# A change to a kernel

A Trainium2 kernel in raw Bass. Each change is traced through the code before it is run; then its result is given, and at the end why.

## The inputs

From the reference program:

~~~python
D_MODEL = 1024
BATCH = 1
SEQ = 256
DEPTH = 1
CHUNK = 64
D_POOL = D_MODEL // 2
POOL_WINDOWS = (2, 4, 8, 16)
POOL_GROUPS = len(POOL_WINDOWS)
POOL_GROUP_DIM = D_POOL // POOL_GROUPS
D_CONV = D_MODEL // 2
CONV_WIDTH = 3
D_IN = D_POOL + 3 * D_CONV + 2 * D_MODEL
N_KEYS = 128
N_EXPERTS = N_KEYS * N_KEYS
PEER_HEADS = 8
PEER_QUERY_DIM = 256
PEER_HALF = PEER_QUERY_DIM // 2
PEER_TOPK = 16
PEER_TOKEN_BLOCK = 128
RMS_EPS = 1e-6
A_HEADS = 8
A_HEAD_DIM = 128
IDX_HEADS = 8
IDX_DIM = 64
TOPK_MAX = 256
Q_BLOCK = 128
REL_BUCKETS = 32
REL_MAX_DIST = 128
B_HEADS = 8
B_HEAD_DIM = D_MODEL // B_HEADS
B_CHUNK = 64
C_HEADS = 4
C_QK_DIM = 256
C_V_DIM = 512
C_CHUNK = 128
N_GROUPS = 4
EXPERTS_PER_GROUP = 8
N_EXPERTS_2 = N_GROUPS * EXPERTS_PER_GROUP
EXPERT_TOPK = 2
D_EXPERT = 512
EPS = 1e-6
A_WIDTH = A_HEADS * A_HEAD_DIM
B_WIDTH = B_HEADS * B_HEAD_DIM
C_QK_WIDTH = C_HEADS * C_QK_DIM
C_V_WIDTH = C_HEADS * C_V_DIM
N_IN = sum(IN_SPLITS)
_drawn_inputs = setup_inputs
def setup_inputs(seed=0):
    out = dict(first_inputs(seed))
    for name, value in second_inputs(seed + 1).items():
        if name != "x":
            out[name + "_2"] = value
    return out
def setup_inputs(seed=0):
    import zlib
    import numpy as np
    out = dict(_drawn_inputs(seed))
    spreads = {}
    factors = {'pool_scale': 2.871,
     'rel_bias_2': 2.79,
     'norm2_g_2': 3.129,
     'hgrn_norm_g_2': 8.0,
     'router_group_b_2': 8.0,
     'router_expert_b_2': 8.0}
    for name, (base, spread) in spreads.items():
        noise = np.random.default_rng([zlib.crc32(name.encode()), seed]).standard_normal(out[name].shape)
        drawn = base * np.exp(spread * noise) if base else spread * noise
        out[name] = jnp.asarray(drawn.astype(out[name].dtype))
    for name, factor in factors.items():
        out[name] = (out[name] * factor).astype(out[name].dtype)
    return out
~~~

## The kernel

This version passes the check below. Parts that the changes do not touch are left out, as marked.

~~~python
from collections import Counter
from contextlib import ExitStack
import numpy as np
import concourse.bass as bass
from concourse import mybir
F32 = mybir.dt.float32
F32R = mybir.dt.float32r
U32 = mybir.dt.uint32
I32 = mybir.dt.int32
ALU = mybir.AluOpType
ACT = mybir.ActivationFunctionType
AX = mybir.AxisListType
P = 128
# ... lines 14 to 20 stand in the diff
ATT_SCALE = float(128) ** -0.5
C_ID, C_IOTA = 0, 128
# ... lines 23 to 25 left out
def r3(ap, n):
    return ap.rearrange("p (a b) -> p a b", a=n)
def free_dims(ap, *dims):
    return bass.AP(tensor=ap.tensor, offset=ap.offset, ap=[list(ap.ap[0])] + [list(d) for d in dims])
class Sig:
    def __init__(self, sem):
        self.sem, self.n, self.seen = sem, 0, Counter()
    def up(self, ins, by=1):
        ins.then_inc(self.sem, by)
        self.n += by
        return ins
    def turn(self, who, times=1):
        self.seen[who] += times
        return self.sem, self.seen[who]
class Chain:
    def __init__(self, e, sem):
        self.e, self.sem, self.n = e, sem, 0
# ... lines 43 to 45 left out
        self.e.wait_ge(self.sem, self.n)
class Chunk:
# ... lines 48 to 54 stand in the diff
        self.lo_number = lo_number
        if view.ndim == 3:
            hi, lo = (t.rearrange("p (k n) -> p k n", k=view.shape[1]) for t in (hi, lo))
        self.hi, self.lo = hi, lo
class Weights:
    def __init__(self, ring, sem, tag):
        self.ring = ring
        self.landed = [sem(f"landed{i}{tag}") for i in range(len(ring))]
        self.hi = sem("hi" + tag)
        self.lo = {"V": sem("lo_v" + tag), "G": sem("lo_g" + tag)}
        self.ada = sem("ada" + tag)
        self.chunks, self.ada_steps, self.hi_count, self.lo_count = [], 0, 0, Counter()
        self.through = {}
    def chunk(self, src):
# ... lines 69 to 73 left out
    def raw(self, src):
        c = self.chunk(src)
        c.raw = True
        return c
    def ada_pair(self, src):
        pair = [self.chunk(s) for s in halves(src)]
        for c in pair:
            self.ada_steps += 4
            c.ada = self.ada_steps
        return pair
    def split(self, parts, bufs, srcs, engines, cut):
# ... lines 85 to 101 left out
class Splitting:
    def __init__(self, w, bufs):
        self.w, self.bufs, self.parts = w, bufs, []
        self.made, self.taken, self.through = Counter(), Counter(), {}
    def expect(self, srcs, engines, cut):
        self.w.split(self.parts, self.bufs, srcs, engines, cut)
    def scalar(self, e, upto):
        while self.made["act"] < min(upto, len(self.parts)):
            p = self.parts[self.made["act"]]
            self.made["act"] += 1
            if p is p.chunk.parts[0]:
                e.wait_ge(*self.w.ready(p.chunk))
            if p.n >= PARTS:
                e.wait_ge(*self.through[p.n - PARTS])
            e.activation(p.hi, p.view, ACT.Copy).then_inc(self.w.hi, 1)
    def lows(self, e, eng, upto):
        while self.made[eng] < min(upto, len(self.parts)):
            p = self.parts[self.made[eng]]
            self.made[eng] += 1
            if p.eng == eng:
                e.wait_ge(self.w.hi, p.number + 1)
                e.tensor_tensor(p.lo, p.view, p.hi.bitcast(F32), ALU.subtract).then_inc(self.w.lo[eng], 1)
    def take(self, e, who):
        self.taken[who] += 1
        upto = self.taken[who] - 1 + PARTS
        if who == "act":
            self.scalar(e, upto)
        elif who == "pe":
            p = self.parts[self.taken[who] - 1]
            e.wait_ge(self.w.lo[p.eng], p.lo_number + 1)
            return p
        else:
            self.lows(e, who, upto)
class Banks:
    def __init__(self, ps, sem, tag, usable=tuple(range(8))):
        self.ps, self.usable = ps, list(usable)
        self.made = sem("made" + tag)
        self.out = [sem(f"out{i}{tag}") for i in range(8)]
        self.uses, self.at, self.count, self.done, self.next = [0] * 8, {}, 0, {}, 0
    def claim(self, e, key):
        b = self.usable[self.next % len(self.usable)]
        self.next += 1
        if self.uses[b]:
            e.wait_ge(self.out[b], self.uses[b])
        self.at[key] = (b, self.uses[b])
        self.uses[b] += 1
        return self.ps[b]
    def told(self, ins, key):
        ins.then_inc(self.made, 1)
        self.count += 1
        self.done[key] = (self.made, self.count)
        return self.done[key]
    def ap(self, key):
        return self.ps[self.at[key][0]]
    def full(self, key):
        return self.done[key]
    def taken(self, key):
        b, use = self.at[key]
        return self.out[b], use + 1
    def emptied(self, ins, key):
        ins.then_inc(self.out[self.at[key][0]], 1)
        return ins
def halves(src):
    return [src[:, 0:HALF], src[:, HALF:2 * HALF]]
def pair(src, n):
    return [src[2 * n], src[2 * n + 1]]
# ... lines 168 to 174 left out
def lay_out(ctx, nc, a, out):
    m = Box()
    m.a_in, m.output = a, out
    m.tags = 0
    def sem(name):
        return ctx.enter_context(nc.semaphore("s_" + name))
    def sig(*names):
        for name in names:
            m.sigs[name] = Sig(sem(name))
    def sb(name, n, dt=F32):
        return ctx.enter_context(nc.sbuf_tensor(name, [P, n], dt))
# ... lines 186 to 193 stand in the diff
    m.cid = sb("cid", 144)
    m.st = sb("st", 104)
    m.ps = [ctx.enter_context(nc.psum_tensor(f"ps{i}", [P, 512], F32))[:, :] for i in range(8)]
# ... lines 197 to 199 left out
    m.ident, m.iota = m.cid[:, C_ID:C_ID + 128], m.cid[:, C_IOTA:C_IOTA + 16]
    m.w = Weights(ring, sem, "")
    m.b = Banks(m.ps, sem, "")
    m.own = {k: sem("own_" + k) for k in ("act", "dve", "dve2")}
    sig("d_x", "d_small", "d_const", "d_rr", "d_rb", "d_sk", "d_adab", "d_row0", "d_row1", "d_row2", "d_row3",
        "d_mod0", "d_mod1", "d_att", "d_lb", "d_rev", "d_hgrn", "d_ret", "d_moe", "d_out")
    sig("norm_sum", "norm_ms", "norm_root", "normed", "high", "ones", "stage_end", "silu_c")
# ... lines 207 to 215 stand in the diff
    s.cs, s.csg, m.one = m.st[:, 16:24], m.st[:, 24:32], m.st[:, 32:33]
    s.hT = (r3(ar(scope, 2048, F32R), 8), r3(ar(scope, 2048, F32R), 8))
# ... lines 218 to 223 left out
    s.zb, s.zv = (r3(ar(scope, 1024), 4) for _ in range(2))
    s.cy = s.zv
# ... lines 226 to 232 stand in the diff
        s.sp.expect(pair(a["w_in"], n), "G" if n in (0, 4) else "GV", "cols")
        s.ada.append(m.w.ada_pair(a["ada_w_2"][n]))
    s.sp.expect(pair(a["wbp"], 0), "GV", "wide")
    for n in range(6, 8):
        s.sp.expect(pair(a["w_in"], n), "GV", "cols")
        s.ada.append(m.w.ada_pair(a["ada_w_2"][n]))
    s.sp.expect(pair(a["wbc"], 0), "GV", "wide")
    s.wo = [[m.w.raw(src) for src in halves(a["w_out"][n])] for n in range(2)]
    scope.close()
# ... lines 242 to 277 stand in the diff
    s.hT = (r3(ar(scope, 2048, F32R), 8), r3(ar(scope, 2048, F32R), 8))
    s.mT = r3(ar(scope, 2048), 8)
# ... lines 280 to 286 stand in the diff
            s.sp.expect(pair(w2, n), eng, "cols")
    def n_(eng, *ns):
        for n in ns:
            s.sp.expect(pair(w2, n), eng, "rows")
    t_("V", 4), t_("G", 0, 1, 2, 3), n_("G", 5, 6), t_("G", 27), t_("GV", 28)
    s.wa = [m.w.raw(wa[n]) for n in range(4)]
    m.bias_at = s.sp.parts[0].chunk.n + RING
# ... lines 294 to 299 left out
    at, inner = Box(), ExitStack()
    m.att = at
    at.aq_f, at.ak_f = ar(inner, 2048), ar(inner, 2048)
    at.aq, at.ak = r3(at.aq_f, 8), r3(at.ak_f, 8)
    at.iq = r3(ar(inner, 1024), 4)
    at.ikE, at.ikO = ar(inner, 256), ar(inner, 256)
    at.iw = r3(ar(inner, 16), 2)
    at.bias = [r3(ar(inner, 8 * 128), 8), r3(ar(inner, 8 * 256), 8)]
    at.Ls = [ar(inner, 8 * 128), ar(inner, 8 * 256)]
    at.sc, at.sc2 = ([ar(inner, 128), ar(inner, 256)] for _ in range(2))
    at.m8, at.mx = ar(inner, 8), ar(inner, 48)
    first = ExitStack()
    at.wsm = ar(first, 8 * 136)
    at.wsh, at.wsl = ar(first, 8 * 136, F32R), ar(first, 8 * 136, F32R)
    at.flip, at.tri = ar(first, 128), ar(first, 128)
    first.close()
    at.av = r3(ar(inner, 2048), 2)
    inner.close()
    at.PT = [[r3(at.aq_f[:, 0:1024], 8), None], [r3(at.aq_f[:, 1024:2048], 8), r3(at.Ls[0], 8)]]
    sig("keys_zero", "small_hi", "small_lo", "causal", "logits", "att_exp", "att_p", "rows_ready")
    h, inner = Box(), ExitStack()
# ... lines 321 to 333 left out
    r, inner = Box(), ExitStack()
    m.rt = r
    r.cq, r.ck = ar(inner, 2048), ar(inner, 2048)
    r.ocT = r3(ar(inner, 16 * 256), 16)
    r.rt1, r.rt2 = ar(inner, 1024), ar(inner, 1024)
    r.at0, r.at1 = r3(ar(inner, 1024), 4), r3(ar(inner, 512), 4)
    r.cv = [r3(ar(inner, 1024), 2) for _ in range(2)]
    r.cg = [r3(ar(inner, 1024), 2) for _ in range(2)]
    r.oc = [r3(r.rt1, 2), r3(r.rt2, 2)]
    r.tab, r.cst = ar(inner, 1536), ar(inner, 40)
# ... lines 344 to 349 stand in the diff
    o.hT = r3(ar(scope, 2048), 8)
    o.xg = [r3(ar(scope, 1024), 8) for _ in range(2)]
# ... lines 352 to 354 left out
    o.sgb = [ar(scope, 512) for _ in range(2)]
    o.hge = [ar(scope, 512) for _ in range(2)]
# ... lines 357 to 365 left out
    last = [ring[(len(m.w.chunks) + i) % RING] for i in range(RING)]
    early, then = cqk + rest, oct_
    o.w = Weights(early + then + last, sem, "_e")
# ... lines 369 to 373 left out
    o.at = {(name, q): [o.w.raw(a[name][q, k]) for k in range(8)] for name, q in order}
# ... lines 375 to 386 left out
        ps = m.b.claim(e, sub(key, kp))
# ... lines 388 to 394 left out
    for half in range(2):
        ps = m.b.claim(e, sub(key, half))
# ... lines 397 to 409 left out
    ps = [m.b.claim(e, sub(key, tt)) for tt in range(2)]
    for q in range(4):
        p = sp.take(e, "pe")
        for tt in range(2):
# ... lines 414 to 433 left out
        ps = m.b.claim(e, (key, tt, n))
# ... lines 435 to 441 left out
def pe_ada(m, e, s, first, last, loads):
    def summed(n):
        ps = m.b.claim(e, ("mod", n))
        e.wait_ge(m.w.ada, s.ada[n - first][1].ada)
# ... lines 446 to 457 left out
def pour(steps, n=2):
    for _ in range(n):
        next(steps, None)
def pe_mixers1(m, e):
    s, b = m.s1, m.b
    e.wait_ge(m.ones.sem, 1)
    ada = pe_ada(m, e, s, 0, 8, (m.d_small.sem, 32))
# ... lines 465 to 468 left out
    for key in "pcbv":
        for _ in pe_cols(m, e, s.sp, key, s.hT):
            pour(ada)
    for br in range(2):
        part = 0
# ... lines 474 to 491 left out
        for q in range(4):
# ... lines 493 to 495 left out
            if br:
                pour(ada, 1)
    e.wait_ge(*m.merged.turn("pe"))
    for tt in range(2):
        pe_raw_out(m, e, "wo1", s.mT, s.wo, tt)
    pour(ada, 100)
def pe_retrieval(m, e):
    s, b = m.s2, m.b
# ... lines 504 to 546 stand in the diff
        ps, w = m.b.claim(e, (key, u)), r3(c.ap, 8)
# ... lines 548 to 552 left out
        m.w.through[c.n] = m.b.told(ins, (key, u))
def run(steps):
    for _ in steps:
        pass
# ... lines 557 to 565 left out
    for key, rows, cols in (("ik", 128, slice(0, 128)), ("iwT", 8, slice(128, 136))):
# ... lines 567 to 573 left out
    ps = b.claim(e, "iw")
# ... lines 575 to 579 left out
    for tt in range(2):
        n = 128 * (tt + 1)
        qs = slice(tt * 128, tt * 128 + 128)
        for hp in range(4):
# ... lines 584 to 590 left out
    for tt in range(2):
# ... lines 592 to 600 left out
    for tt in range(2):
        n = 128 * (tt + 1)
        qs = slice(tt * 128, tt * 128 + 128)
        for hp in range(4):
# ... lines 605 to 614 left out
    for tt in range(2):
# ... lines 616 to 636 left out
def pe_recurrence(m, e):
    s, h, b = m.s3, m.hg, m.b
    b3 = lambda ap: r3(ap, 8)
    for key in (("bf", 0), ("bf", 1), ("bq", 0), ("bq", 1)):
        run(pe_cols(m, e, s.sp, key, s.hT))
    def filling():
        for key in ("bi", "bg"):
# ... lines 644 to 648 left out
    def products(lv, hf, lhs, rhs):
        for q in range(2 * hf, 2 * hf + 2):
            ps = b.claim(e, ("lv", lv, q))
            for j in range(4):
                hd, half = (4 * q + j) // 2, j % 2
# ... lines 654 to 670 left out
        ps = b.claim(e, ("cross", q))
# ... lines 672 to 677 left out
    for tt in range(2):
# ... lines 679 to 697 left out
    for key in (("cq", 0), ("cq", 1), ("ck", 0), ("ck", 1)):
# ... lines 699 to 709 left out
        ps = b.claim(e, ("ra", h))
# ... lines 711 to 722 left out
        for tt in range(2):
# ... lines 724 to 736 left out
    ps = []
# ... lines 738 to 751 left out
    for tt in range(2):
# ... lines 753 to 758 left out
    ps = b.claim(e, "route")
# ... lines 760 to 762 left out
    for tt in range(2):
# ... lines 764 to 768 left out
    ps = b.claim(e, "count")
# ... lines 770 to 775 left out
def pe_four(m, e, key, ps, lhs, chunk, j0, first, last):
    w = r3(chunk.ap, 4)
    e.wait_ge(*m.s4.w.ready(chunk))
    for j in range(4):
        ins = e.matmul(ps[32 * j:32 * j + 32, :], lhs[:, j0 + 32 * j:j0 + 32 * j + 32], w[:, j, :],
                       start=first, stop=last)
    m.s4.w.through[chunk.n] = m.b.told(ins, key)
def pe_experts(m, e):
    o, b = m.s4, m.b
    def gathered(q):
# ... lines 786 to 795 left out
    def up(name, q):
        ps = b.claim(e, (name, q))
        for i in range(2):
            e.wait_ge(*b.taken(("xg", q, i)))
            for k in range(4 * i, 4 * i + 4):
                pe_four(m, e, (name, q), ps, o.xg[q % 2][:, k, :], o.at[name, q][k], 0, k == 0, k == 7)
    def turned(q):
        ps = b.claim(e, ("turn", q))
# ... lines 804 to 807 left out
    def places():
# ... lines 809 to 826 left out
        for tt in range(2):
# ... lines 828 to 830 left out
    b.usable = [4, 5, 6, 7]
    b.next = 4 * ((b.next + 3) // 4)
    sums = [[b.claim(e, ("sum4", tt, n)) for n in range(2)] for tt in range(2)]
    b.usable = [0, 1, 2, 3]
    e.wait_ge(*m.picked.turn("pe"))
    gathered(0)
    for tt in range(2):
# ... lines 838 to 841 left out
    e.wait_ge(*m.picked.turn("pe"))
# ... lines 843 to 871 left out
        for tt in range(2):
# ... lines 873 to 877 left out
        for tt in range(2):
# ... lines 879 to 887 left out
    for tt in range(2):
# ... lines 889 to 903 left out
def act_out(m, e, key, dst, fn=ACT.Copy, n=2):
    e.wait_ge(*m.b.full(key))
    m.b.emptied(e.activation(dst, r3(m.b.ap(key), n), fn), key)
def act_norm(m, e, src, junk, tiles=(0, 1)):
    first, end = tiles[0], tiles[-1] + 1
    ss, ms, sq = m.st[:, 0:2], m.st[:, 2 + first:2 + end], m.st[:, 4 + first:4 + end]
    for tt in tiles:
        ins = e.activation(junk, src[:, tt, :], ACT.Square, accum_out=ss[:, tt:tt + 1])
# ... lines 912 to 920 left out
def act_cols(m, e, sp, key, dst, n, fn=ACT.Copy, off=None, free=()):
    for half in range(2):
        for j in range(2):
            sp.take(e, "act")
            if j:
                if half == 0 and free:
                    e.wait_ge(*free)
                d = dst[:, 4 * n + 2 * half:4 * n + 2 * half + 2, :]
                act_out(m, e, sub(key, half), d if off is None else d[:, :, off:off + 256], fn)
            yield
def act_rows(m, e, sp, key, dst, n, free=()):
    for q in range(4):
        sp.take(e, "act")
        if q == 3:
            if free:
                e.wait_ge(*free)
# ... lines 937 to 964 left out
def act_mixers1(m, e):
# ... lines 966 to 981 left out
    ada = act_ada(m, e, s, 0, 8)
    for key, dst, off in (("p", s.pp[0], 16), ("c", s.cu, 2), ("b", s.zb, 0), ("v", s.zv, 0)):
        for _ in act_cols(m, e, s.sp, key, dst, 0, off=off):
            pour(ada)
    for br in range(2):
# ... lines 987 to 990 left out
        part = 0
        for n in range(2):
            free = b.taken(("br", 0, 3)) if br and n == 0 else ()
            for _ in act_cols(m, e, s.sp, ("gate1", br, n), s.sg, n, ACT.Sigmoid, free=free):
                pour(ada)
                if part == 4 and br == 0:
                    for half in range(2):
                        e.wait_ge(*b.full(("pool", half)))
# ... lines 999 to 1008 left out
    for tt in range(2):
        e.wait_ge(*b.taken(("wo1", tt, 1)))
        act_norm(m, e, m.x, s.pf_f, (tt,))
    pour(ada, 100)
def act_retrieval(m, e):
    s, b, a = m.s2, m.b, m.a_in
    m.d_sk.up(e.dma_start(s.sk_f, a["skT"]), 16)
# ... lines 1016 to 1038 stand in the diff
        act_row(m, e, m.d_row0, 0, a["norm1_g_2"][0, :])
        e.wait_ge(m.d_mod0.sem, 64)
# ... lines 1041 to 1049 stand in the diff
        e.wait_ge(*m.fin_a.turn("act"))
        m.a(e.activation(s.junk, xs, ACT.Square, accum_out=ss[:, 0:1]))
# ... lines 1052 to 1059 stand in the diff
            if begin <= c0 < end:
                at, each = share(PICK_STEPS, (end - begin) // 2, (c0 - begin) // 2)
                if at <= EXPO_STEP < at + each:
                    expo(tt, q)
        if 200 <= c0 < 236:
# ... lines 1065 to 1075 stand in the diff
    e.wait_ge(m.d_mod1.sem, 96)
def act_attention(m, e):
    s, t, b, a = m.s3, m.att, m.b, m.a_in
# ... lines 1079 to 1081 left out
    act_turn_split(m, e, "hT3", s.hT[0], 8)
# ... lines 1083 to 1092 left out
    for tt in range(2):
        n = 128 * (tt + 1)
        for hp in range(4):
# ... lines 1096 to 1105 left out
    for tt in range(2):
# ... lines 1107 to 1111 left out
    for tt in range(2):
# ... lines 1113 to 1120 left out
    for tt in range(2):
# ... lines 1122 to 1124 left out
def act_recurrence(m, e):
# ... lines 1126 to 1135 left out
    def filling():
        for key, dst in (("bi", h.bi), ("bg", h.bg)):
            for n in range(2):
                yield from act_rows(m, e, s.sp, (key, n), dst, n)
        for n in range(2):
            free = b.taken(("ma", 3)) if n == 0 else ()
# ... lines 1142 to 1161 left out
    for tt in range(2):
# ... lines 1163 to 1171 left out
def act_retention(m, e):
    s, r, b, a = m.s3, m.rt, m.b, m.a_in
    m.d_ret.up(e.dma_start(r.tab, a["cst"][:, C_COS:C_COS + 1536]), 16)
    for key, dst in (("cq", r.cq), ("ck", r.ck)):
# ... lines 1176 to 1184 left out
        for tt in range(2):
# ... lines 1186 to 1195 left out
        for tt in range(2):
# ... lines 1197 to 1203 left out
    for n in range(2):
        free = m.merged.turn("act", 2) if n == 0 else ()
# ... lines 1206 to 1220 left out
    for tt in range(2):
# ... lines 1222 to 1232 left out
def act_experts(m, e):
    o, b = m.s4, m.b
    def gathered(q, i):
        key = ("xg", q, i)
# ... lines 1237 to 1266 left out
        for tt in range(2):
# ... lines 1268 to 1271 left out
def scalar_program(m, e):
# ... lines 1273 to 1276 left out
    barrier(m, e, 2, ("pick", 255))
# ... lines 1278 to 1290 left out
        for tt in range(2):
# ... lines 1292 to 1300 left out
    for tt in range(2):
# ... lines 1302 to 1310 left out
def dve_norm(m, e, src, g, dst, tiles=(0, 1)):
    first, end = tiles[0], tiles[-1] + 1
# ... lines 1313 to 1317 left out
    for tt in tiles:
        ins = e.scalar_tensor_tensor(out=dst[:, tt, :], in0=src[:, tt, :], scalar=m.st[:, 6 + tt:7 + tt], in1=g,
                                     op0=ALU.mult, op1=ALU.mult)
# ... lines 1321 to 1326 left out
def dve_out(m, e, key, dst, n=2):
    e.wait_ge(*m.b.full(key))
    m.b.emptied(e.tensor_copy(dst, r3(m.b.ap(key), n)), key)
def dve_ada(m, e, s, first, last):
    for n in range(first, last):
        i = n % 2
        for k in range(8):
# ... lines 1334 to 1341 left out
            else:
                e.wait_ge(m.w.ada, c.ada - 4 + k % 4)
                ins = e.scalar_tensor_tensor(out=s.msum[i], in0=w, scalar=m.s1.csg[:, k:k + 1], in1=s.msum[i],
                                             op0=ALU.mult, op1=ALU.add)
            ins.then_inc(m.w.ada, 1)
# ... lines 1347 to 1350 left out
def dve_gated(m, e, key, mT, m0, sgs, tmp, first, last=False):
# ... lines 1352 to 1358 left out
    ins = e.tensor_tensor(m_, m_, tmp, ALU.add)
# ... lines 1360 to 1363 left out
def dve_mixers1(m, e):
# ... lines 1365 to 1369 left out
    ada = dve_ada(m, e, s, 0, 8)
    for _ in range(16):
# ... lines 1372 to 1381 left out
        ins = e.tensor_tensor(s.pf[:, lv, :], s.pp[lv + 1][:, 0, 16:272], s.invc[:, lv * 256:lv * 256 + 256], ALU.mult)
# ... lines 1383 to 1393 left out
    for br in range(2):
# ... lines 1395 to 1397 left out
        for part in range(8):
# ... lines 1399 to 1410 left out
        for q in range(4):
# ... lines 1412 to 1414 left out
            if br:
                pour(ada, 1)
    for tt in range(2):
        for n in range(2):
            xs = m.x[:, tt, n * 512:n * 512 + 512]
            e.wait_ge(*b.full(("wo1", tt, n)))
# ... lines 1421 to 1427 stand in the diff
    left = total
    for t in range(turn + 1):
        n = -(-left // (turns - t))
        at = total - left
        left -= n
    return at, n
def bc(ap2, off, *dims):
    return free_dims(ap2[:, off:off + 1], *dims)
def dve_top16(m, e, src, tmp, vals, idx):
    m.v(e.max(vals[:, 0:8], src))
    yield
    m.v(e.max_index(idx[:, 0:8], vals[:, 0:8], src))
    yield
    m.v(e.match_replace(tmp, vals[:, 0:8], src, -BIG))
    yield
    m.v(e.max(vals[:, 8:16], tmp))
# ... lines 1444 to 1464 stand in the diff
        if half == 0:
            m.v(e.tensor_scalar(s.fa[:, fr], s.fp[:, fr], 4, None, ALU.logical_shift_right))
        else:
            m.v(e.tensor_scalar(s.fa[:, fr], s.fp[:, fr], 15, None, ALU.bitwise_and))
# ... lines 1469 to 1493 stand in the diff
    m.v(e.tensor_reduce(tot, w3, AX.X, ALU.add))
# ... lines 1495 to 1501 stand in the diff
    yield from dve_softmax(m, e, tt, q)
# ... lines 1503 to 1521 stand in the diff
    def finish(tt):
        xs, rows, c = m.x[:, tt, :], s.hN[:, tt, :], 34 + 12 * tt
        ss, ms, sq, r, t, rr = (m.st[:, c + 2 * q:c + 2 * q + 2] for q in range(6))
        for n in range(2):
            xn = m.x[:, tt, n * 512:n * 512 + 512]
            e.wait_ge(*b.full(("sum", tt, n)))
            b.emptied(e.tensor_tensor(xn, xn, b.ap(("sum", tt, n)), ALU.add), ("sum", tt, n))
            e.wait_ge(*b.taken(("sum", tt, n)))
# ... lines 1530 to 1539 left out
        m.v(e.scalar_tensor_tensor(out=rows, in0=rows, scalar=rr[:, 1:2], in1=m.grow[1], op0=ALU.mult, op1=ALU.mult))
# ... lines 1541 to 1549 stand in the diff
            m.v(e.scalar_tensor_tensor(out=m.grow[1], in0=m.grow[1], scalar=1.0, in1=m.grow[0],
                                       op0=ALU.add, op1=ALU.mult))
        for begin, end, tt, q in PICK_PLAN:
            if begin <= c0 < end:
                if begin == c0:
                    steps[tt, q] = dve_chosen(m, e, tt, q)
                pour(steps[tt, q], share(PICK_STEPS, (end - begin) // 2, (c0 - begin) // 2)[1])
        if c0 == 200:
            e.wait_ge(m.d_adab.sem, 16)
        if 200 <= c0 < 236:
# ... lines 1560 to 1567 stand in the diff
    for _ in range(n):
        sp.take(e, "V")
def dve_attention(m, e):
    s, t, b = m.s3, m.att, m.b
    dve_turn_split(m, e, "hT3", *s.hT, 8)
# ... lines 1573 to 1579 left out
    for tt in range(2):
# ... lines 1581 to 1592 left out
        diag = sc[:, tt * 128:tt * 128 + 128]
# ... lines 1594 to 1596 left out
        for _ in range(7):
# ... lines 1598 to 1603 left out
    m.rows_ready.up(e.scalar_tensor_tensor(out=m.grow[1], in0=m.grow[1], scalar=1.0, in1=m.grow[3],
                                           op0=ALU.add, op1=ALU.mult))
# ... lines 1606 to 1610 left out
    for tt in range(2):
        n = 128 * (tt + 1)
        L3 = r3(t.Ls[tt], 8)
        for hp in range(4):
# ... lines 1615 to 1619 left out
        for hp in range(4):
            e.wait_ge(*b.taken(("logit", tt, hp)))
# ... lines 1622 to 1626 left out
    for tt in range(2):
# ... lines 1628 to 1640 left out
    for tt in range(2):
# ... lines 1642 to 1647 left out
def dve_recurrence(m, e):
# ... lines 1649 to 1651 left out
    def forget(n):
        half, bk3 = slice(n * 1024, n * 1024 + 1024), b3(h.bk)
# ... lines 1654 to 1662 left out
    def summed(n):
        half = slice(n * 1024, n * 1024 + 1024)
# ... lines 1665 to 1701 left out
    def kept(mask, lv, before, hf):
        for q in range(2 * hf, 2 * hf + 2):
            e.wait_ge(*b.full(("lv", lv, q)))
            if before is not None:
                e.wait_ge(*b.taken(("lv", before, q)))
# ... lines 1707 to 1713 left out
    done = [None, "diag", 0, 1, 2, 3, 4, 5, 6]
# ... lines 1715 to 1744 left out
    for tt in range(2):
        e.wait_ge(*b.full(("ho", tt, 0)))
        b.emptied(e.tensor_copy(oN[:, tt, 0:512], b.ap(("ho", tt, 0))), ("ho", tt, 0))
    for tt in range(2):
# ... lines 1749 to 1784 left out
    for i, (key, src, n) in enumerate((("cq", r.cq, 0), ("cq", r.cq, 1), ("ck", r.ck, 0), ("ck", r.ck, 1))):
# ... lines 1786 to 1790 left out
        for tt in range(2):
# ... lines 1792 to 1798 left out
        key = ("ra", h)
# ... lines 1800 to 1815 left out
        for tt in range(2):
# ... lines 1817 to 1847 left out
    for tt in range(2):
# ... lines 1849 to 1875 left out
def dve_routing(m, e):
# ... lines 1877 to 1896 left out
    ps = b.ap("count")
    def places(ex, n):
        first = o.sel[:, 0, 32 * ex:32 * ex + 1]
# ... lines 1900 to 1940 left out
def dve_experts(m, e):
    o, b = m.s4, m.b
    steps = dve_gating(m, e)
    def gathered(q, i):
        key = ("xg", q, i)
# ... lines 1946 to 1959 left out
    for tt in range(2):
        view = o.selG[:, tt, :].rearrange("p (e s) -> p e s", e=32)
        ins = e.tensor_tensor(view, o.sel[:, tt, :].rearrange("p (e s) -> p e s", e=32),
                              free_dims(o.gates[:, 32 * tt:32 * tt + 1], [1, 32], [0, 32]), ALU.mult)
# ... lines 1964 to 2008 left out
def vector_program(m, e):
# ... lines 2010 to 2013 left out
    barrier(m, e, 2, ("pick", 255))
# ... lines 2015 to 2033 left out
    for tt in range(2):
        for n in range(2):
            cs = slice(n * 512, n * 512 + 512)
# ... lines 2037 to 2039 left out
def pool_program(m, e):
    s, t, h = m.s1, m.att, m.hg
# ... lines 2042 to 2061 stand in the diff
    m.keys_zero.up(e.memset(t.ikE, 0.0))
# ... lines 2063 to 2076 left out
    s.sp.lows(e, "G", len(s.sp.parts))
    barrier(m, e, 5, ("wo3", 1, 1))
def released(e, w, c):
    for p in c.parts:
        e.wait_ge(w.lo[p.eng], p.lo_number + 1)
    if c.ada is not None:
# ... lines 2083 to 2092 stand in the diff
    e.wait_ge(m.stage_end.sem, 6)
    e.wait_ge(*m.b.full(("pick", 255)))
# ... lines 2095 to 2098 left out
                tensor=m.rr_d.tensor, offset=h * 512 + 128 - tt * 128, ap=[[1, 128], [1, n]])), 16)
# ... lines 2100 to 2106 stand in the diff
    load(e, we, 0, 2)
    e.wait_ge(*b.full(("oc", 3, 1)))
    load(e, we, 2, 6)
    e.wait_ge(m.oc_hi.sem, 4)
    e.wait_ge(m.oc_lo.sem, 4)
    load(e, we, 6, 8)
# ... lines 2113 to 2119 left out
def build(nc, a, out):
    with ExitStack() as ctx:
# ... lines 2122 to 2124 left out
        def _(e):
            tensor_program(m, e)
        @block.scalar
        def _(e):
            scalar_program(m, e)
        @block.vector
        def _(e):
            vector_program(m, e)
        @block.gpsimd
        def _(e):
            pool_program(m, e)
        @block.sync
        def _(e):
# ... lines 2138 to 2170 left out
def kernel(**inputs):
# ... lines 2172 to 2174 left out
    def cols(w, cw=512):
# ... lines 2176 to 2184 left out
    aq, ak, av, iq, ik, iw, bq, bf, bi, bg, cq, ck, cv, cg, ga, gb, gc = (
# ... lines 2186 to 2228 left out
~~~

## The check

Each version is built for the chip and then run in the instruction-level simulator with its race detector on. The run must end, and the outputs must be finite and agree with the reference within bounds. A version can fail by a data race, a semaphore race, a deadlock, NaN or inf, wrong values, a read of memory that it has not written, or a refusal by the build. The simulator fills memory that was never written with NaN and refuses most reads of bytes that still belong to an earlier tile.

## Change 1, to the kernel above

~~~diff
--- before.py
+++ after.py
@@ -14,7 +14,7 @@
 RING = 6
 HALF = 2048
 PARTS = 4
-NGB = 9
+EARLY = 12
 SLOTS = 32
 BIG = 3.0e38
 IDX_SCALE = float(512) ** -0.5
@@ -48,7 +48,7 @@
     def __init__(self, n, src, ring):
         self.n, self.src, self.slot = n, src, n % len(ring)
         self.ap = ring[self.slot]
-        self.parts, self.ada, self.raw = [], None, False
+        self.parts, self.ada, self.raw, self.picked = [], None, False, None
 class Part:
     def __init__(self, n, number, chunk, view, hi, lo, eng, lo_number):
         self.n, self.number, self.chunk, self.view, self.eng = n, number, chunk, view, eng
@@ -186,8 +186,6 @@
     def ar(scope, n, dt=F32):
         m.tags += 1
         return scope.enter_context(nc.sbuf_tensor(f"t{m.tags}", [P, n], dt))[:, :]
-    def split_bufs(scope):
-        return [(ar(scope, 1024, F32R), ar(scope, 1024, F32R)) for _ in range(PARTS)]
     ring = [sb(f"ring{i}", HALF)[:, :] for i in range(RING)]
     x_t = sb("x", 2048)
     m.grow = [sb(f"g{i}", 1024)[:, :] for i in range(4)]
@@ -207,9 +205,13 @@
     sig("pools", "pool_hi", "conv_y", "conv_hi", "conved", "merged")
     sig("index", "diff", "expo", "dotted", "gelu", "weighted", "diag", "row_scale", "fin_a", "fin_sq", "fin_ms",
         "fin_root", "finished", "gone")
-    m.gathered = [Sig(sem(f"gathered{i}")) for i in range(NGB)]
-    hold_scope = ExitStack()
+    m.gathered = [Sig(sem(f"gathered{i}")) for i in range(16)]
+    hold_scope, split_scope, gathers = ExitStack(), ExitStack(), ExitStack()
     m.hold = ar(hold_scope, 2048)
+    m.split = [ar(gathers, 2048) for _ in range(PARTS)]
+    gathers.close()
+    bufs = [(ar(split_scope, 1024, F32R), ar(split_scope, 1024, F32R)) for _ in range(PARTS)]
+    sp = Splitting(m.w, bufs)
     s, scope = Box(), ExitStack()
     m.s1 = s
     s.pgw, s.invc, s.pcs, s.cvw, s.adab = ar(scope, 512), ar(scope, 1024), ar(scope, 4), ar(scope, 12), ar(scope, 512)
@@ -226,7 +228,7 @@
     s.abT = tuple(r3(ar(scope, 1024, F32R), 4) for _ in range(2))
     s.mT = r3(ar(scope, 2048), 8)
     s.tmp = r3(ar(scope, 512), 2)
-    s.sp = Splitting(m.w, split_bufs(scope))
+    s.sp = sp
     s.msum, s.modr = ([ar(scope, 512) for _ in range(2)] for _ in range(2))
     s.ada = []
     for n in range(6):
@@ -242,36 +244,44 @@
     s, scope = Box(), ExitStack()
     m.s2 = s
     s.hN = r3(m.hold, 2)
+    S_f = ar(scope, 2 * 16 * 128)
+    s.S = S_f.rearrange("p (t h k) -> p t h k", t=2, h=16)
     s.idx = ar(scope, 256).bitcast(U32)
     s.wts, s.act = ar(scope, 256), ar(scope, 256)
-    s.S = ar(scope, 2 * 16 * 128).rearrange("p (t h k) -> p t h k", t=2, h=16)
     s.S2 = ar(scope, 256)
     tops, topi, topf = ar(scope, 512), ar(scope, 512).bitcast(U32), ar(scope, 512)
     s.tops_f, s.topi_f, s.topf_f = tops, topi, topf
     s.tops, s.topi = (t.rearrange("p (t h k) -> p t h k", t=2, h=16) for t in (tops, topi))
-    s.cand = ar(scope, 2048)
-    s.junk = s.cand[:, 0:1024]
+    s.cand, s.junk = ar(scope, 512), ar(scope, 1024)
     s.fs = ar(scope, 256)
     s.fp, s.fa = ar(scope, 256).bitcast(U32), ar(scope, 256).bitcast(U32)
     s.faf = ar(scope, 256)
     s.ab = [ar(scope, 256) for _ in range(2)]
     s.sm = ar(scope, 64)
-    s.qT_f = ar(scope, 4096)
-    s.qT = r3(s.qT_f, 16)
-    inner = ExitStack()
-    s.hT = (r3(ar(inner, 2048, F32R), 8), r3(ar(inner, 2048, F32R), 8))
-    s.rb, s.ohb, s.rrs = ar(inner, 8), ar(inner, 512), ar(inner, 512)
-    s.sp = Splitting(m.w, split_bufs(inner))
-    s.sk_f = ar(inner, 2048)
-    s.sk = r3(s.sk_f, 16)
-    for n in range(4):
-        s.sp.expect(pair(a["w_q"], n), "G", "cols")
-    s.ada = [m.w.ada_pair(a["ada_w_2"][n]) for n in range(8, 12)]
-    inner.close()
-    s.gb = [s.qT_f[:, 0:2048], s.qT_f[:, 2048:4096]] + [ar(scope, 2048) for _ in range(NGB - 2)]
+    s.q_f = ar(scope, 2048)
+    s.q = r3(s.q_f, 8)
     s.diag = [ar(scope, 128) for _ in range(4)]
     s.adab = ar(scope, 512)
-    s.msum, s.modr = ([ar(scope, 512) for _ in range(2)] for _ in range(2))
+    s.msum, s.modr = ([S_f[:, n:n + 512], S_f[:, n + 512:n + 1024]] for n in (0, 1024))
+    free = [ar(scope, 2048) for _ in range(2)]
+    hT = [ar(gathers, 2048) for _ in range(2)]
+    gathers.close()
+    s.hT = tuple(r3(ar(scope, 2048, F32R), 8) for _ in range(2))
+    s.rb, s.ohb, s.rrs = ar(scope, 8), ar(scope, 512), ar(scope, 512)
+    s.sk_f = ar(scope, 2048)
+    s.sk = r3(s.sk_f, 16)
+    s.sp, s.q0 = sp, len(sp.parts)
+    for n in range(4):
+        s.sp.expect(pair(a["w_q"], n), ("G", "G", "GGVG", "VGVG")[n], "cols")
+    s.wq = [p.chunk for p in s.sp.parts[s.q0::2]]
+    s.ada = [m.w.ada_pair(a["ada_w_2"][n]) for n in range(8, 12)]
+    places = free + m.split + hT + [s.sk_f, s.q_f] + [c.ap for c in s.wq[2:]]
+    s.place = [0, 1, 10, 11, 12, 13, 14, 15, 0, 1, 10, 11] + [(2 + c) % 10 for c in range(256 - EARLY)]
+    s.gb = [places[n] for n in s.place]
+    s.before = [max((d for d in range(c) if s.place[d] == s.place[c]), default=None) for c in range(256)]
+    for c in range(EARLY):
+        if s.place[c] >= 10:
+            s.wq[s.place[c] - 8].picked = c
     scope.close()
     s, scope = Box(), ExitStack()
     m.s3 = s
@@ -280,7 +290,7 @@
     s.sg = r3(m.hold, 8)
     s.rel = ar(scope, 512)
     s.tmp = r3(s.rel, 2)
-    s.sp = Splitting(m.w, split_bufs(scope))
+    s.sp = Splitting(m.w, bufs)
     w2, wa, wb, wc = a["w_in_2"], a["w_branch_a_2"], a["w_branch_b_2"], a["w_branch_c_2"]
     def t_(eng, *ns):
         for n in ns:
@@ -344,6 +354,7 @@
     r.sjunk = s.rel
     inner.close()
     scope.close()
+    split_scope.close()
     sig("rotated", "r_sum", "r_ms", "r_root", "cg_sig", "oc_hi", "oc_lo", "residual", "h3")
     o, scope = Box(), ExitStack()
     m.s4 = o
@@ -504,43 +515,52 @@
     e.wait_ge(*m.normed.turn("pe", 2))
     pe_turn(m, e, "hT2", s.hN, 8)
     e.wait_ge(*b.taken(("hT2", 3)))
-    def scores(q):
-        e.wait_ge(*b.taken(("q", q, 0)))
-        e.wait_ge(*b.taken(("q", q, 1)))
+    def scores(head):
+        e.wait_ge(*b.taken(("q", head // 2, head % 2)))
+        ps = b.claim(e, ("score", head))
         for tt in range(2):
-            ps = b.claim(e, ("score", q, tt))
-            for j in range(4):
-                hp = 4 * q + j
-                ins = e.matmul(ps[:, j * 128:j * 128 + 128], s.qT[:, hp, tt * 128:tt * 128 + 128], s.sk[:, hp, :],
+            for j in range(2):
+                ins = e.matmul(ps[:, (2 * tt + j) * 128:(2 * tt + j + 1) * 128],
+                               s.q[:, 2 * (head % 4) + j, tt * 128:tt * 128 + 128], s.sk[:, 2 * head + j, :],
                                start=True, stop=True)
-            b.told(ins, ("score", q, tt))
+        b.told(ins, ("score", head))
+    sums = []
+    def pin(tt):
+        sums.append([b.claim(e, ("sum", tt, n)) for n in range(2)])
+        b.usable = [i for i in b.usable if i not in [b.at["sum", tt, n][0] for n in range(2)]]
+        b.next = 0
+    def column(col):
+        tt, first, last = col // 128, col % 128 == 0, col % 128 == 127
+        e.wait_ge(*m.diag.turn("pe"))
+        v = s.gb[col]
+        e.matmul(sums[tt][0], s.diag[col % 4], v[:, 1024:1536], start=first, stop=last)
+        ins = e.matmul(sums[tt][1], s.diag[col % 4], v[:, 1536:2048], start=first, stop=last)
+        b.told(ins, ("pick", col))
+        if last:
+            for n in range(2):
+                b.done["sum", tt, n] = b.done["pick", col]
     e.wait_ge(m.d_sk.sem, 16)
     for n in range(4):
         for part, _ in enumerate(pe_cols(m, e, s.sp, ("q", n), s.hT)):
-            if n and part == 0:
-                scores(n - 1)
-    scores(3)
+            p = 4 * n + part
+            if p and p % 2 == 0:
+                scores(p // 2 - 1)
+            if p == 13:
+                pin(0)
+            if p in (13, 15):
+                column(p - 13)
+                column(p - 12)
+    scores(7)
     ps = b.claim(e, "rr")
     e.wait_ge(m.d_rb.sem, 32)
     b.told(e.matmul(ps[0:8, :], s.rb[0:32, :], s.ohb[0:32, :], start=True, stop=True), "rr")
     ada = pe_ada(m, e, s, 8, 12, (m.d_adab.sem, 16))
-    sums = [[b.claim(e, ("sum", tt, n)) for n in range(2)] for tt in range(2)]
-    pinned = {b.at["sum", tt, n][0] for tt in range(2) for n in range(2)}
-    b.usable = [i for i in range(8) if i not in pinned]
-    b.next = 4 * ((b.next + 3) // 4)
-    for c0 in range(0, 256, 2):
+    pin(1)
+    for c0 in range(4, 256, 2):
         if 200 <= c0 < 236:
             pour(ada)
-        for col in range(c0, c0 + 2):
-            tt, first, last = col // 128, col % 128 == 0, col % 128 == 127
-            e.wait_ge(*m.diag.turn("pe"))
-            v = s.gb[col % NGB]
-            e.matmul(sums[tt][0], s.diag[col % 4], v[:, 1024:1536], start=first, stop=last)
-            ins = e.matmul(sums[tt][1], s.diag[col % 4], v[:, 1536:2048], start=first, stop=last)
-            b.told(ins, ("pick", col))
-            if last:
-                for n in range(2):
-                    b.done["sum", tt, n] = b.done["pick", col]
+        column(c0)
+        column(c0 + 1)
     b.usable = list(range(8))
 def pe_merge(m, e, key, chunks, oT):
     for u, c in enumerate(chunks):
@@ -1016,23 +1036,45 @@
     m.d_rb.up(e.dma_start(s.rb[0:32, :], a["rel_bias_2"]), 16)
     m.d_rb.up(e.dma_start(s.ohb, a["cst"][:, C_OH:C_OH + 512]), 16)
     act_turn_split(m, e, "hT2", s.hT[0], 8)
-    def scores(q):
-        for tt in range(2):
-            act_out(m, e, ("score", q, tt), s.S[:, tt, 4 * q:4 * q + 4, :], n=4)
-    def expo(tt, q):
-        fr = slice(tt * 128 + 32 * q, tt * 128 + 32 * q + 32)
+    def scores(head):
+        key = ("score", head)
+        e.wait_ge(*b.full(key))
+        b.emptied(e.activation(s.S[:, :, 2 * head:2 * head + 2, :],
+                               b.ap(key).rearrange("p (t h k) -> p t h k", t=2, h=2), ACT.Copy), key)
+    def expo(tt, q, heads=(0, 1)):
+        first = tt * 128 + 32 * q + 16 * heads[0]
+        fr = slice(first, first + 16 * len(heads))
         e.wait_ge(*m.diff.turn("act"))
         m.expo.up(e.activation(s.wts[:, fr], s.wts[:, fr], ACT.Exp))
+    def gelu(c0):
+        e.wait_ge(*m.dotted.turn("act"))
+        m.gelu.up(e.activation(s.act[:, c0:c0 + 2], s.act[:, c0:c0 + 2], ACT.Gelu))
+    def diags(c0):
+        e.wait_ge(*m.weighted.turn("act"))
+        for col in range(c0, c0 + 2):
+            if col >= 4:
+                e.wait_ge(*b.full(("pick", col - 4)))
+            m.diag.up(e.activation(s.diag[col % 4], m.ident, ACT.Copy, scale=s.wts[:, col:col + 1]))
     for n in range(4):
-        for part, _ in enumerate(act_cols(m, e, s.sp, ("q", n), s.qT, n)):
-            if n and part == 0:
-                scores(n - 1)
-    scores(3)
+        for part, _ in enumerate(act_cols(m, e, s.sp, ("q", n), s.q, n % 2)):
+            p = 4 * n + part
+            if p and p % 2 == 0:
+                scores(p // 2 - 1)
+            if p % 2 == 0 and p >= 8:
+                e.wait_ge(*b.full(("score", p // 2 - 4)))
+            if p == 7:
+                expo(0, 0, (0,))
+            if p in (11, 14):
+                gelu(0 if p == 11 else 2)
+            if p in (12, 15):
+                diags(0 if p == 12 else 2)
+    scores(7)
     e.wait_ge(*b.full("rr"))
     b.emptied(e.activation(s.rrs[0:8, :], b.ap("rr")[0:8, :], ACT.Copy), "rr")
     e.wait_ge(*b.taken("rr"))
     m.d_rr.up(e.dma_start(m.rr_d, s.rrs[0:8, :]), 16)
-    expo(0, 0)
+    gelu(4)
+    expo(0, 0, (1,))
     ada = act_ada(m, e, s, 8, 12)
     def rows():
         m.d_adab.up(e.dma_start(s.adab[0:12, :], a["ada_b_2"].rearrange("o (n c) -> (o n) c", n=12)), 16)
@@ -1041,9 +1083,6 @@
         e.wait_ge(m.d_mod1.sem, 64)
         act_row(m, e, m.d_row1, 1, m.mod_d[1, :])
         act_row(m, e, m.d_row3, 3, m.mod_d[0, :])
-    def gelu(c0):
-        e.wait_ge(*m.dotted.turn("act"))
-        m.gelu.up(e.activation(s.act[:, c0:c0 + 2], s.act[:, c0:c0 + 2], ACT.Gelu))
     def finish(tt):
         xs, rows, c = m.x[:, tt, :], s.hN[:, tt, :], 34 + 12 * tt
         ss, ms, sq = (m.st[:, c + 2 * q:c + 2 * q + 2] for q in range(3))
@@ -1052,8 +1091,7 @@
         m.fin_sq.up(e.activation(s.junk, rows, ACT.Square, accum_out=ss[:, 1:2]))
         e.wait_ge(*m.fin_ms.turn("act"))
         m.fin_root.up(e.activation(sq, ms, ACT.Sqrt))
-    gelu(0)
-    for c0 in range(0, 256, 2):
+    for c0 in range(4, 256, 2):
         if c0 == ROWS_AT:
             rows()
         for begin, end, tt, q in PICK_PLAN:
@@ -1065,11 +1103,7 @@
             pour(ada)
         if c0 + 2 < 256:
             gelu(c0 + 2)
-        e.wait_ge(*m.weighted.turn("act"))
-        for col in range(c0, c0 + 2):
-            if col >= 4:
-                e.wait_ge(*b.full(("pick", col - 4)))
-            m.diag.up(e.activation(s.diag[col % 4], m.ident, ACT.Copy, scale=s.wts[:, col:col + 1]))
+        diags(c0)
         if c0 in (134, 254):
             finish(c0 // 200)
     e.wait_ge(m.d_mod0.sem, 96)
@@ -1421,7 +1455,7 @@
             b.emptied(e.tensor_tensor(xs, xs, b.ap(("wo1", tt, n)), ALU.add), ("wo1", tt, n))
         dve_norm(m, e, m.x, m.grow[1], r3(m.hold, 2), (tt,))
     pour(ada, 100)
-PICK_PLAN = ((0, 20, 0, 1), (20, 50, 0, 2), (50, 80, 0, 3), (80, 112, 1, 0), (112, 140, 1, 1), (140, 170, 1, 2), (170, 200, 1, 3))
+PICK_PLAN = ((4, 20, 0, 1), (20, 50, 0, 2), (50, 80, 0, 3), (80, 112, 1, 0), (112, 140, 1, 1), (140, 170, 1, 2), (170, 200, 1, 3))
 PICK_STEPS, EXPO_STEP = 49, 45
 ROWS_AT = 60
 def share(total, turns, turn):
@@ -1444,21 +1478,22 @@
     yield
     m.v(e.max_index(idx[:, 8:16], vals[:, 8:16], tmp))
     yield
-def dve_picks(m, e, tt, q):
-    s = m.s2
-    o, first = tt * 256 + 64 * q, tt * 128 + 32 * q
-    fr = slice(first, first + 32)
-    cq = s.cand[:, 512 * q:512 * q + 512]
-    grid = free_dims(cq, [256, 2], [16, 16], [1, 16])
-    e.wait_ge(*m.b.taken(("score", q, tt)))
-    for hp in range(4 * q, 4 * q + 4):
-        yield from dve_top16(m, e, s.S[:, tt, hp, :], s.S2[:, 0:128], s.tops[:, tt, hp, :], s.topi[:, tt, hp, :])
-    m.v(e.tensor_copy(s.topf_f[:, o:o + 64], s.topi_f[:, o:o + 64]))
-    yield
-    m.v(e.tensor_tensor(grid, bc(s.tops_f, o, [32, 2], [1, 16], [0, 16]),
-                        bc(s.tops_f, o + 16, [32, 2], [0, 16], [1, 16]), ALU.add))
-    yield
-    for h in range(2):
+def dve_picks(m, e, tt, q, heads=(0, 1)):
+    s, nh = m.s2, len(heads)
+    o, first = tt * 256 + 64 * q + 32 * heads[0], tt * 128 + 32 * q + 16 * heads[0]
+    fr = slice(first, first + 16 * nh)
+    cq = s.cand[:, 0:256 * nh]
+    grid = free_dims(cq, [256, nh], [16, 16], [1, 16])
+    for h in heads:
+        e.wait_ge(*m.b.taken(("score", 2 * q + h)))
+        for hp in range(4 * q + 2 * h, 4 * q + 2 * h + 2):
+            yield from dve_top16(m, e, s.S[:, tt, hp, :], s.S2[:, 0:128], s.tops[:, tt, hp, :], s.topi[:, tt, hp, :])
+    m.v(e.tensor_copy(s.topf_f[:, o:o + 32 * nh], s.topi_f[:, o:o + 32 * nh]))
+    yield
+    m.v(e.tensor_tensor(grid, bc(s.tops_f, o, [32, nh], [1, 16], [0, 16]),
+                        bc(s.tops_f, o + 16, [32, nh], [0, 16], [1, 16]), ALU.add))
+    yield
+    for h in range(nh):
         f0 = first + h * 16
         yield from dve_top16(m, e, cq[:, h * 256:h * 256 + 256], s.S2, s.fs[:, f0:f0 + 16], s.fp[:, f0:f0 + 16])
     for half in range(2):
@@ -1469,25 +1504,25 @@
         yield
         m.v(e.tensor_copy(s.faf[:, fr], s.fa[:, fr]))
         yield
-        m.v(e.tensor_tensor(grid, bc(s.faf, first, [16, 2], [1, 16], [0, 16]),
-                            bc(m.iota, 0, [0, 2], [0, 16], [1, 16]), ALU.is_equal))
+        m.v(e.tensor_tensor(grid, bc(s.faf, first, [16, nh], [1, 16], [0, 16]),
+                            bc(m.iota, 0, [0, nh], [0, 16], [1, 16]), ALU.is_equal))
         yield
-        m.v(e.tensor_tensor(grid, grid, bc(s.topf_f, o + 16 * half, [32, 2], [0, 16], [1, 16]), ALU.mult))
+        m.v(e.tensor_tensor(grid, grid, bc(s.topf_f, o + 16 * half, [32, nh], [0, 16], [1, 16]), ALU.mult))
         yield
-        m.v(e.tensor_reduce(s.ab[half][:, fr], free_dims(cq, [16, 32], [1, 16]), AX.X, ALU.add))
+        m.v(e.tensor_reduce(s.ab[half][:, fr], free_dims(cq, [16, 16 * nh], [1, 16]), AX.X, ALU.add))
         yield
     m.v(e.scalar_tensor_tensor(out=s.ab[0][:, fr], in0=s.ab[0][:, fr], scalar=128.0, in1=s.ab[1][:, fr],
                                op0=ALU.mult, op1=ALU.add))
     yield
     m.index.up(e.tensor_copy(s.idx[:, fr], s.ab[0][:, fr]))
     yield
-def dve_softmax(m, e, tt, q):
-    s = m.s2
-    first = tt * 128 + 32 * q
-    fr = slice(first, first + 32)
-    w3, f3 = r3(s.wts[:, fr], 2), r3(s.fs[:, fr], 2)
-    tot, inv = (s.sm[:, 32 * tt + o + 2 * q:32 * tt + o + 2 * q + 2] for o in (0, 8))
-    m.diff.up(e.tensor_tensor(w3, f3, free_dims(s.fs[:, first:first + 1], [16, 2], [0, 16]), ALU.subtract))
+def dve_softmax(m, e, tt, q, heads=(0, 1)):
+    s, nh = m.s2, len(heads)
+    first, head = tt * 128 + 32 * q + 16 * heads[0], 2 * q + heads[0]
+    fr = slice(first, first + 16 * nh)
+    w3, f3 = r3(s.wts[:, fr], nh), r3(s.fs[:, fr], nh)
+    tot, inv = (s.sm[:, 32 * tt + o + head:32 * tt + o + head + nh] for o in (0, 8))
+    m.diff.up(e.tensor_tensor(w3, f3, free_dims(s.fs[:, first:first + 1], [16, nh], [0, 16]), ALU.subtract))
     yield
     yield
     e.wait_ge(*m.expo.turn("dve"))
@@ -1495,7 +1530,7 @@
     yield
     m.v(e.reciprocal(inv, tot))
     yield
-    m.v(e.tensor_tensor(w3, w3, free_dims(inv, [1, 2], [0, 16]), ALU.mult))
+    m.v(e.tensor_tensor(w3, w3, free_dims(inv, [1, nh], [0, 16]), ALU.mult))
     yield
 def dve_chosen(m, e, tt, q):
     yield from dve_picks(m, e, tt, q)
@@ -1503,19 +1538,11 @@
 def dve_retrieval(m, e):
     s, b = m.s2, m.b
     dve_turn_split(m, e, "hT2", *s.hT, 8)
-    now = iter(())
-    for n in range(4):
-        for part in range(4):
-            if part == 0 and n == 1:
-                now = dve_picks(m, e, 0, 0)
-            pour(now, 16)
-    run(now)
-    run(dve_softmax(m, e, 0, 0))
     ada = dve_ada(m, e, s, 8, 12)
     def dots(c0):
         for col in range(c0, c0 + 2):
-            g = s.gb[col % NGB]
-            e.wait_ge(*m.gathered[col % NGB].turn("dve", 16))
+            g = s.gb[col]
+            e.wait_ge(*m.gathered[s.place[col]].turn("dve", 16))
             ins = e.tensor_tensor_reduce(out=g[:, 0:1024], in0=g[:, 0:1024], in1=s.hN[:, col // 128, :], scale=1.0,
                                          scalar=0.0, op0=ALU.mult, op1=ALU.add, accum_out=s.act[:, col:col + 1])
         m.dotted.up(ins)
@@ -1541,9 +1568,28 @@
         e.wait_ge(m.d_row3.sem, 16)
         m.finished.up(e.tensor_tensor(rows, rows, m.grow[3], ALU.add))
         m.v(e.scalar_tensor_tensor(out=xs, in0=xs, scalar=r[:, 0:1], in1=m.grow[2], op0=ALU.mult, op1=ALU.mult))
+    def weighted(c0):
+        e.wait_ge(*m.gelu.turn("dve"))
+        m.weighted.up(e.tensor_tensor(s.wts[:, c0:c0 + 2], s.wts[:, c0:c0 + 2], s.act[:, c0:c0 + 2], ALU.mult))
+    run(dve_picks(m, e, 0, 0, (0,)))
+    s.sp.lows(e, "V", s.q0 + 11)
+    soft, now = dve_softmax(m, e, 0, 0, (0,)), dve_picks(m, e, 0, 0, (1,))
+    pour(soft, 1)
+    pour(now, 8)
+    run(soft)
+    s.sp.lows(e, "V", s.q0 + 13)
     dots(0)
+    pour(now, 5)
+    weighted(0)
+    s.sp.lows(e, "V", s.q0 + 15)
+    dots(2)
+    pour(now, 6)
+    weighted(2)
+    dots(4)
+    run(now)
+    run(dve_softmax(m, e, 0, 0, (1,)))
     steps = {}
-    for c0 in range(0, 256, 2):
+    for c0 in range(4, 256, 2):
         if c0 == ROWS_AT + 50:
             e.wait_ge(m.d_row0.sem, 16)
             e.wait_ge(m.d_row1.sem, 16)
@@ -1560,8 +1606,7 @@
             pour(ada)
         if c0 + 2 < 256:
             dots(c0 + 2)
-        e.wait_ge(*m.gelu.turn("dve"))
-        m.weighted.up(e.tensor_tensor(s.wts[:, c0:c0 + 2], s.wts[:, c0:c0 + 2], s.act[:, c0:c0 + 2], ALU.mult))
+        weighted(c0)
         if c0 in (134, 254):
             finish(c0 // 200)
 def takes(e, sp, n):
@@ -2042,20 +2087,23 @@
     m.ones.up(e.memset(m.one, 1.0))
     m.ones.up(e.memset(s.pp[0][:, :, 0:16], 0.0))
     m.ones.up(e.memset(s.cu[:, :, 0:2], 0.0))
-    s.sp.lows(e, "G", len(s.sp.parts))
+    s = m.s2
+    s.sp.lows(e, "G", s.q0 + 3)
     barrier(m, e, 1, ("mod", 7))
-    s = m.s2
-    s.sp.lows(e, "G", len(s.sp.parts))
-    e.wait_ge(*m.b.full(("score", 3, 1)))
+    s.sp.lows(e, "G", s.q0 + 10)
     for col in range(256):
-        if col == 4:
-            e.wait_ge(m.d_rr.sem, 16)
-        if col % 32 == 0:
+        if col in (3, 6, 8):
+            s.sp.lows(e, "G", s.q0 + 12 + 2 * (0, 3, 6, 8).index(col) - 2)
+        if col % 32 == 0 or col == 16:
             e.wait_ge(*m.index.turn("pool"))
-        if col >= NGB:
-            e.wait_ge(*m.b.full(("pick", col - NGB)))
-        m.gathered[col % NGB].up(e.indirect_dma_start(
-            out=s.gb[col % NGB], out_offset=None, in_=m.a_in["expert_uv"],
+        if s.before[col] is not None:
+            e.wait_ge(*m.b.full(("pick", s.before[col])))
+        elif s.place[col] >= 10:
+            released(e, m.w, s.wq[s.place[col] - 8])
+        if col == EARLY:
+            e.wait_ge(*m.b.full(("score", 7)))
+        m.gathered[s.place[col]].up(e.indirect_dma_start(
+            out=s.gb[col], out_offset=None, in_=m.a_in["expert_uv"],
             in_offset=bass.IndirectOffsetOnAxis(ap=s.idx[:, col:col + 1], axis=0)), 16)
     barrier(m, e, 2, ("pick", 255))
     s = m.s3
@@ -2083,10 +2131,18 @@
         e.wait_ge(w.ada, c.ada)
     if c.raw:
         e.wait_ge(*w.through[c.n])
-def load(e, w, first, end):
+def given_back(e, m, c):
+    released(e, m.w, c)
+    if c.picked is not None:
+        e.wait_ge(*m.b.full(("pick", c.picked)))
+def load(e, w, first, end, m=None):
     for c in w.chunks[first:end]:
         if c.n >= len(w.ring):
-            released(e, w, w.chunks[c.n - len(w.ring)])
+            before = w.chunks[c.n - len(w.ring)]
+            if before.picked is None:
+                released(e, w, before)
+            else:
+                given_back(e, m, before)
         e.dma_start(c.ap, c.src).then_inc(w.landed[c.slot], 16)
 def load_bias(m, e):
     e.wait_ge(m.d_rr.sem, 16)
@@ -2100,7 +2156,7 @@
 def sync_program(m, e):
     w, we, b = m.w, m.s4.w, m.b
     e.wait_ge(m.d_x.sem, 48)
-    load(e, w, 0, m.bias_at)
+    load(e, w, 0, m.bias_at, m)
     load_bias(m, e)
     load(e, w, m.bias_at, len(w.chunks))
     e.wait_ge(*b.full(("ra", 3)))
~~~

### Trace

1. Hunks in order.
- `NGB` goes; `EARLY = 12`; `Chunk` gains `picked`.
- `split_bufs` becomes one shared `bufs` (4 pairs) with an alias `m.split`; stages 1 and 2 share one `Splitting`; `gathered` grows from 9 to 16 semaphores.
- Stage 2 layout: `S_f` also holds `msum`/`modr`; `cand` 512 and `junk` 1024; `q_f` 2048; the w_q engines are `("G", "G", "GGVG", "VGVG")[n]`; new `wq`, `place`, `gb`, `before`, `picked`.
- Stage 3 reuses `bufs`; `split_scope.close()` follows it.
- PE: scores per head, `pin`, `column`, columns 0-3 inside the projections.
- ACT: per-head scores, early `gelu`/`diags`, the loop from 4.
- DVE: `heads` arguments, explicit `lows` for "V", early `dots`/`weighted`.
- Pool: partial `lows` for "G" mixed with gathers; new waits.
- Sync: `given_back` waits on picks.

2. Space, since stage 2 is tight. Fixed: ring 49152, x 8192, grow 16384, cid 576, st 416, hold 8192, bufs 32768 = 115680 B. Scope: S 16384, idx/wts/act 3072, S2 1024, tops 6144, cand 2048, junk 4096, fs/fp/fa/faf 4096, ab 2048, sm 256, q 8192, diag 2048, adab 2048, free 16384, hT 16384, rb 32, ohb/rrs 4096, sk 8192 = 96544 B. Total 212224 B. The Trainium skill's SBUF page gives about 208 KiB usable, so about 600 B remain. Lines 197 to 199 are unseen.

3. Do the aliases line up? `m.split` takes 4 × 2048 words, `gathers.close()` frees them, and `bufs` takes 8 × 1024 words from the same start. The hT pair does the same. `msum`/`modr` cover words 0..2047 of `S_f`, which is tt = 0; its picks finish by column 80 and `ada` starts at 200. These hold.

4. Places. `places` = free 0,1; split 2..5; hT 6,7; sk 8; q 9; `wq[2:]` 10..15. `s.place` begins 0,1,10,11,12,13,14,15,0,1,10,11 and column 12 takes place 2. `before[8]` = 0, `before[9]` = 1, `before[10]` = 2, `before[11]` = 3, `before[20]` = 8, `before[22]` = 12. Can column 12 overwrite live split data? `if col == EARLY` waits on `("score", 7)`, a matmul issued after every projection; the tensor page says matmuls complete in program order. Closed for hT, sk and q too.

5. Loader. `picked` ends as 10, 11, 4, 5, 6, 7 for `wq[2]`..`wq[7]`. The chunk after `wq[7]` reuses the slot of `wq[2]`, so it waits for pick 10. The second `load` without `m` starts at `bias_at`, whose predecessors belong to stage 3 with `picked` None. Closed.

6. Parts of w_q. Four parts per n, 16 in all, two to a chunk: `s.wq = [p.chunk for p in s.sp.parts[s.q0::2]]` names eight chunks. Relative to q0, the strings give parts 0..9 G, 10 V, 11 G, 12 V, 13 G, 14 V, 15 G. The body of `split` is left out, but DVE's calls `q0 + 11`, `q0 + 13`, `q0 + 15` end just after 10, 12 and 14, which agrees; DVE makes no later `lows` call in stage 2, so a V part 15 would have no maker there at all. Part 15 is therefore Pool's.

7. Stage 1 hand-over. ACT's last stage 1 take has upto q0 - 1 + 4 = q0 + 3, so hi exists for parts 0, 1, 2. Pool's `s.sp.lows(e, "G", s.q0 + 3)` asks for exactly those. Closed.

8. Pool loop by hand. Before it: `lows(e, "G", s.q0 + 10)` makes parts up to 9.
- col 0, 1: wait index 1; places 0 and 1; no release wait.
- col 2: place 10, `released(wq[2])` = parts 4, 5, made.
- col 3: the call gives 12 + 2·1 - 2 = 12, so part 11 is made. `wq[3]` = parts 6, 7. Passes.
- col 4: `wq[4]` = parts 8, 9. Passes.
- col 5: `wq[5]` = parts 10 (V) and 11 (G). DVE makes 10 with `lows(e, "V", s.q0 + 11)`. Passes.
- col 6: 12 + 2·2 - 2 = 14, so part 13 is made; `wq[6]` = 12 (V), 13 (G). DVE makes 12 before `dots(0)`. Passes.
- col 7: not in `(3, 6, 8)`, so no lows. Place 15, `before[7]` is None, so the branch is `released(e, m.w, s.wq[15 - 8])`, i.e. `wq[7]` = parts 14, 15.

9. What meets column 7's wait? `released` does `e.wait_ge(w.lo[p.eng], p.lo_number + 1)` for each part. For part 14 DVE supplies it. For part 15 it is `w.lo["G"]` at the count that part 15's own subtract brings. Only `lows(e, "G", ...)` on Pool increments that semaphore, and the next such call is at col 8, giving 12 + 2·3 - 2 = 16. That instruction stands behind the wait on the same queue. Could `lo["G"]` be higher already? Its increments run in part order and stop after part 13, exactly one short. Pool waits for itself.

10. Spread of the stall. PE's take of part 15 waits on the same `lo["G"]`, so `column(2)`, `column(3)` and `scores(7)` never issue; sync stays at its waits for picks 10 and later. Nothing else lets Pool go. This depends on no timing.

11. Remaining places. ACT's overwrite of q: head 4 is written after `e.wait_ge(*b.full(("score", p // 2 - 4)))` with p = 8, placed between j = 0 and the copy at j = 1; closed. PE's `column(0)` at p = 13 needs `diags(0)` at ACT p = 12, which needs `gelu(0)` at p = 11 and gathers 0 and 1, all before col 7; no earlier cycle. `idx` columns 16..31 are guarded by `col == 16`; DVE writes them apart from the 0..15 that Pool reads. Place semaphores: gathers 0 and 8 share one, separated by pick 0. The score copy reads a [2, 2, 128] view of one bank, legal for ScalarE.

12. Weighing. The build appears to fit, with about 600 B to spare on what is printed. No race is found on the way to column 7. The wait at column 7 for part 15's low half, whose maker comes at column 8 on the same engine, is certain on every schedule. The forecast is that the run stops with Pool, PE and the others waiting.

Verdict before the run: it deadlocks (chance of passing: 4 in 100).

### Result

The version deadlocked.

~~~text
DeadlockException: Deadlock detected!
simulate(): machine quiescent with 48 timeline(s) still parked — deadlock:
  core 0 I-10428: parked on SemWait { wait: SyncWait { sync_type: semaphore, id: 110, ant_name: Some("s_made"), wait_mode: sem_ge_imm, wait_value: Some(91), wait_reg: None }, receive_overhead_ns: 8 }
  core 0 I-12870: parked on SemWait { wait: SyncWait { sync_type: semaphore, id: 158, ant_name: Some("s_expo"), wait_mode: sem_ge_imm, wait_value: Some(2), wait_reg: None }, receive_overhead_ns: 7 }
  core 0 I-1644: parked on SemWait { wait: SyncWait { sync_type: semaphore, id: 108, ant_name: Some("s_lo_g"), wait_mode: sem_ge_imm, wait_value: Some(37), wait_reg: None }, receive_overhead_ns: 29 }
[cut]
~~~

## Trying a fix

Steps 8 and 9 found it. `s_lo_g` at 37 likely is part 15: 24 "G" lows from stage 1, if "GV" alternates, plus 13. Column 7 needs that low; the tuple supplies it at column 8. Both 8s must become 7. The message is cut.

~~~diff
--- before.py
+++ after.py
@@ -2093,6 +2093,6 @@
     s.sp.lows(e, "G", s.q0 + 10)
     for col in range(256):
-        if col in (3, 6, 8):
-            s.sp.lows(e, "G", s.q0 + 12 + 2 * (0, 3, 6, 8).index(col) - 2)
+        if col in (3, 6, 7):
+            s.sp.lows(e, "G", s.q0 + 12 + 2 * (0, 3, 6, 7).index(col) - 2)
         if col % 32 == 0 or col == 16:
             e.wait_ge(*m.index.turn("pool"))
~~~

Pool now makes part 15 before `released(wq[7])`. Its high half comes from ACT's take at p = 12, which needs `gelu(0)` and gathers 0 and 1, both issued earlier, so no new cycle appears. PE then reaches `column(2)`, `column(3)` and `scores(7)`, which free columns 10 to 12. No space or count changes. The risk is a fault never reached before: the later buffer reuse, or the dropped `d_rr` wait on Pool. Passing is likelier than not. Chance of passing: 77 in 100.

The patched version passed the check.

The run confirms that the reordered `lows` ends the deadlock and that nothing behind it fails this check; the patched version was not run on a chip. It cures the fault and gives up no overlap: gather 7 needs part 15 in any case. "Both 8s must become 7" is too strong: giving part 15 to "V" and letting DVE make it behind `dots(0)` and ahead of every DVE wait that itself needs part 15 should serve too, though that was not run. The reading of 37 guessed at the left-out `split`. The printed lines name no engine, and PE's take of part 15 waits for the same count as Pool, so the line with 37 may be PE's and Pool's own line may be among those cut.

## Why change 1 failed

The deciding rule comes from the code: a queue that waits for a count which only its own later instructions can bring never goes on. Before the change Pool ran `lows` over all its parts and waited for the last score before the first gather, so no gather could stand in front of a subtract that it needed. The Trainium skill's hang page lists unsatisfiable semaphore waits as a cause of hangs, so a chip would hang too (not run).

The trace in hindsight. Steps 8 and 9 decided it. The bounds 12, 14 and 16, the two parts of `wq[7]`, and the sum of 212224 B all hold on a recount. The result settles that the build accepts the layout, since simulation began; step 2 had left lines 197 to 199 open. Step 6 inferred the part order with `split` left out, and step 10 relied on the unseen body of `pe_cols`. The patched version's pass supports, in the simulator only, the closures in steps 3 to 5 and 11.

To carry over. When a change interleaves production steps with waits on one engine's queue, list for each loop trip which item the wait needs and which engine makes it. If it is the same engine, check that the making call stands before the wait on that queue, at or before that trip. If it is another engine, check that nothing it waits for before making the item stands behind this wait.
